# A change to a kernel

A Trainium2 kernel in Tile for eight cores. Each change is traced through the code before it is run; then its result is given, and at the end why.

## The reference

~~~python
import jax, jax.numpy as jnp
from jax import lax
import numpy as np
D_MODEL = 1024
BATCH = 1
SEQ = 1024
DEPTH = 1
N_Q_HEADS = 8
N_KV_HEADS = 2
HEAD_DIM = 64
Q_GROUP = N_Q_HEADS // N_KV_HEADS
ATT_WIDTH = N_Q_HEADS * HEAD_DIM
KV_WIDTH = N_KV_HEADS * HEAD_DIM
WINDOW = 128
ATT_BLOCK = 128
SGU_WIDTH = D_MODEL // 2
SGU_GROUPS = 8
SGU_GROUP_DIM = SGU_WIDTH // SGU_GROUPS
SGU_CHUNK = 128
N_BRANCHES = 2
IN_WIDTH = ATT_WIDTH + 2 * KV_WIDTH + 2 * SGU_WIDTH + N_BRANCHES * D_MODEL
D_FF = 256 * ((8 * D_MODEL // 3 + 255) // 256)
CONV_WIDTH = 3
NORM_EPS = 1e-6
NEG_INF = -1e30
kernel_name = "hybrid_gated_swa_sgu_convffn"
def rmsnorm(x, gain):
    xf = x.astype(jnp.float32)
    y = xf * lax.rsqrt(jnp.mean(xf * xf, axis=-1, keepdims=True) + NORM_EPS)
    return (y * gain.astype(jnp.float32)).astype(x.dtype)
def alibi_slopes():
    return jnp.exp2(-8.0 * (jnp.arange(N_Q_HEADS, dtype=jnp.float32) + 1.0) / N_Q_HEADS)
def sliding_window_attention(q, k, v, q_gain, k_gain, sinks):
    B, S, _ = q.shape
    nb = S // ATT_BLOCK
    q = rmsnorm(q.reshape(B, S, N_Q_HEADS, HEAD_DIM), q_gain)
    k = rmsnorm(k.reshape(B, S, N_KV_HEADS, HEAD_DIM), k_gain)
    v = v.reshape(B, S, N_KV_HEADS, HEAD_DIM)
    qb = q.reshape(B, nb, ATT_BLOCK, N_KV_HEADS, Q_GROUP, HEAD_DIM)
    def band(t):
        tp = jnp.pad(t, ((0, 0), (ATT_BLOCK, 0), (0, 0), (0, 0)))
        tp = tp.reshape(B, nb + 1, ATT_BLOCK, N_KV_HEADS, HEAD_DIM)
        return jnp.concatenate([tp[:, :-1], tp[:, 1:]], axis=2)
    kb, vb = band(k), band(v)
    scores = jnp.einsum('bnqhgd,bnkhd->bnhgqk', qb, kb,
                        preferred_element_type=jnp.float32) * (HEAD_DIM ** -0.5)
    qi = jnp.arange(ATT_BLOCK)[:, None]
    kj = jnp.arange(2 * ATT_BLOCK)[None, :]
    dist = qi + ATT_BLOCK - kj
    key_pos = jnp.arange(nb)[:, None] * ATT_BLOCK - ATT_BLOCK + kj
    valid = ((dist >= 0) & (dist < WINDOW))[None] & (key_pos >= 0)[:, None, :]
    slopes = alibi_slopes().reshape(N_KV_HEADS, Q_GROUP)
    alibi = -slopes[:, :, None, None] * dist.astype(jnp.float32)[None, None]
    scores = jnp.where(valid[None, :, None, None], scores + alibi[None, None], NEG_INF)
    sink = jnp.broadcast_to(
        sinks.astype(jnp.float32).reshape(1, 1, N_KV_HEADS, Q_GROUP, 1, 1),
        scores.shape[:-1] + (1,))
    probs = jax.nn.softmax(jnp.concatenate([scores, sink], axis=-1), axis=-1)[..., :-1]
    out = jnp.einsum('bnhgqk,bnkhd->bnqhgd', probs.astype(v.dtype), vb)
    return out.reshape(B, S, ATT_WIDTH)
def chunked_spatial_gating(u, v, sgu_gain, w_s, b_s):
    B, S, _ = u.shape
    nc = S // SGU_CHUNK
    u = jax.nn.gelu(u)
    v = rmsnorm(jax.nn.gelu(v), sgu_gain)
    vc = v.reshape(B, nc, SGU_CHUNK, SGU_GROUPS, SGU_GROUP_DIM)
    causal = jnp.tril(jnp.ones((SGU_CHUNK, SGU_CHUNK), dtype=bool))
    w = jnp.where(causal[None], w_s, 0)
    mixed = jnp.einsum('gij,bcjgd->bcigd', w, vc) + b_s.T[:, :, None]
    return u * mixed.reshape(B, S, SGU_WIDTH)
def conv_gated_mlp(h, w_up, conv_w, conv_b, w_down):
    S = h.shape[1]
    z = h @ w_up
    zp = jnp.pad(z, ((0, 0), (CONV_WIDTH - 1, 0), (0, 0)))
    zc = conv_b
    for tap in range(CONV_WIDTH):
        zc = zc + conv_w[tap] * zp[:, tap:tap + S]
    gate, val = jnp.split(zc, 2, axis=-1)
    return (jax.nn.silu(gate) * val) @ w_down
def setup_float32(seed: int = 0) -> dict:
    key = jax.random.key(0)
    ks = jax.random.split(key, 20)
    f32 = jnp.float32
    def nrm(k, shape, scale):
        return jax.random.normal(k, shape, f32) * scale
    return {
        "x": nrm(ks[0], (BATCH, SEQ, D_MODEL), 1.0),
        "mix_norm": 1.0 + nrm(ks[1], (DEPTH, D_MODEL), 0.05),
        "w_in": nrm(ks[2], (DEPTH, D_MODEL, IN_WIDTH), D_MODEL ** -0.5),
        "q_norm": 1.0 + nrm(ks[3], (DEPTH, HEAD_DIM), 0.05),
        "k_norm": 1.0 + nrm(ks[4], (DEPTH, HEAD_DIM), 0.05),
        "sinks": nrm(ks[5], (DEPTH, N_Q_HEADS), 0.5),
        "sgu_norm": 1.0 + nrm(ks[6], (DEPTH, SGU_WIDTH), 0.05),
        "w_s": nrm(ks[7], (DEPTH, SGU_GROUPS, SGU_CHUNK, SGU_CHUNK), SGU_CHUNK ** -0.5),
        "b_s": 1.0 + nrm(ks[8], (DEPTH, SGU_GROUPS, SGU_CHUNK), 0.1),
        "w_oa": nrm(ks[9], (DEPTH, ATT_WIDTH, D_MODEL), ATT_WIDTH ** -0.5),
        "w_ob": nrm(ks[10], (DEPTH, SGU_WIDTH, D_MODEL), SGU_WIDTH ** -0.5),
        "w_out": nrm(ks[11], (DEPTH, D_MODEL, D_MODEL), D_MODEL ** -0.5),
        "ffn_norm": 1.0 + nrm(ks[12], (DEPTH, D_MODEL), 0.05),
        "w_up": nrm(ks[13], (DEPTH, D_MODEL, 2 * D_FF), D_MODEL ** -0.5),
        "conv_w": nrm(ks[14], (DEPTH, CONV_WIDTH, 2 * D_FF), CONV_WIDTH ** -0.5),
        "conv_b": nrm(ks[15], (DEPTH, 2 * D_FF), 0.02),
        "w_down": nrm(ks[16], (DEPTH, D_FF, D_MODEL), D_FF ** -0.5),
    }
def reference_float32(x, mix_norm, w_in, q_norm, k_norm, sinks, sgu_norm, w_s, b_s,
              w_oa, w_ob, w_out, ffn_norm, w_up, conv_w, conv_b, w_down):
    splits = (ATT_WIDTH,
              ATT_WIDTH + KV_WIDTH,
              ATT_WIDTH + 2 * KV_WIDTH,
              ATT_WIDTH + 2 * KV_WIDTH + SGU_WIDTH,
              ATT_WIDTH + 2 * KV_WIDTH + 2 * SGU_WIDTH,
              ATT_WIDTH + 2 * KV_WIDTH + 2 * SGU_WIDTH + D_MODEL)
    for l in range(DEPTH):
        h = rmsnorm(x, mix_norm[l])
        proj = h @ w_in[l]
        q, k, v, su, sv, g_a, g_b = jnp.split(proj, splits, axis=-1)
        y_att = sliding_window_attention(q, k, v, q_norm[l], k_norm[l], sinks[l])
        y_sgu = chunked_spatial_gating(su, sv, sgu_norm[l], w_s[l], b_s[l])
        merged = (jax.nn.sigmoid(g_a) * (y_att @ w_oa[l])
                  + jax.nn.sigmoid(g_b) * (y_sgu @ w_ob[l]))
        x = x + merged @ w_out[l]
        x = x + conv_gated_mlp(rmsnorm(x, ffn_norm[l]), w_up[l], conv_w[l], conv_b[l], w_down[l])
    return x
_drawn_inputs = setup_float32
def setup_float32(seed=0):
    import zlib
    import numpy as np
    out = dict(_drawn_inputs(seed))
    spreads = {}
    factors = {'q_norm': 7.881, 'k_norm': 8.0, 'sinks': 200.0, 'sgu_norm': 4.398, 'conv_b': 4.12}
    for name, (base, spread) in spreads.items():
        noise = np.random.default_rng([zlib.crc32(name.encode()), seed]).standard_normal(out[name].shape)
        drawn = base * np.exp(spread * noise) if base else spread * noise
        out[name] = __import__('jax').numpy.asarray(drawn.astype(out[name].dtype))
    for name, factor in factors.items():
        out[name] = (out[name] * factor).astype(out[name].dtype)
    return out
def setup_inputs():
    return {k: jnp.asarray(v).astype(jnp.bfloat16) for k, v in setup_float32(0).items()}
def reference(**inputs):
    out = reference_float32(**{k: v.astype(jnp.float32) for k, v in inputs.items()})
    return jax.tree.map(lambda v: v.astype(jnp.bfloat16), out)
~~~

## The kernel

This version passes the check below.

~~~python
import numpy as np
import ml_dtypes
from concourse import bass, mybir
from concourse.kernels.custom_comms.operand import get_peer_info
from concourse.libnrt import ArmIdentity
G = [list(range(8))]
ARMS = [ArmIdentity(k, n=128) for k in range(128)]
PA = {a.logical: a.pa for a in ARMS}
BF = mybir.dt.bfloat16
F32 = mybir.dt.float32
A = mybir.AluOpType
AF = mybir.ActivationFunctionType
AX = mybir.AxisListType
NFF = 11
LIM = 4
FLIM = 4
DLIM = 8
CH = [(0, 256), (256, 512), (512, 768), (768, 1024)]
def bc(ap, dim, n):
    shape = list(ap.shape)
    shape[dim] = n
    return ap.broadcast_to(shape)
def input_shard_spec():
    return {"x": (None, ("core_a", "core_b"), None)}
def _consts():
    bf = ml_dtypes.bfloat16
    i = np.arange(128)
    m_own = (i[:, None] <= i[None, :]).astype(np.float32)
    big = np.concatenate([m_own, 1.0 - m_own], 1)
    slopes = 2.0 ** -(np.arange(8) + 1.0)
    feat = np.zeros((8, 128, 22))
    for c in range(8):
        for b in range(2):
            for h in range(4):
                s = slopes[c % 2 * 4 + h]
                feat[c, :, (b * 4 + h) * 2] = -s * (b * 128 + i)
                feat[c, :, (b * 4 + h) * 2 + 1] = s
        for b in range(3):
            feat[c, :, 16 + b * 2] = 1.0
            feat[c, :, 17 + b * 2] = -1e30 if c < 2 and b == 0 else i + (b - 1) * 128.0
    mask = (i[None, :] <= i[:, None]).astype(np.int32)
    ind = np.zeros((4, 2, 128))
    for g in range(4):
        ind[g, g // 2, (g % 2) * 64:(g % 2) * 64 + 64] = 1.0
    return big.astype(bf), feat.reshape(1024, 22).astype(bf), mask, ind.reshape(4, 256).astype(bf)
def kernel(tc, ins, outs):
    nc = tc.nc
    out = outs[0]
    big_h, feat_h, mask_h, ind_h = _consts()
    big_d = nc.inline_tensor(big_h, name="c_big")
    feat_d = nc.inline_tensor(feat_h, name="c_feat")
    mask_d = nc.inline_tensor(mask_h, name="c_mask")
    ind_d = nc.inline_tensor(ind_h, name="c_ind")
    x = ins["x"][0]
    w_in = ins["w_in"][0].rearrange("(a p) f -> p a f", p=128)
    w_oa = ins["w_oa"][0].rearrange("(a p) f -> p a f", p=128)
    w_ob = ins["w_ob"][0].rearrange("(a p) f -> p a f", p=128)
    w_o = ins["w_out"][0].rearrange("(a p) f -> p a f", p=128)
    w_up = ins["w_up"][0].rearrange("(a p) f -> p a f", p=128)
    w_dn = ins["w_down"][0].rearrange("(a p) f -> p a f", p=128)
    phalf = nc.tensor.partition_id() % 2
    pother = (phalf + 1) % 2
    vhalf = nc.vector.partition_id() % 2
    vother = (vhalf + 1) % 2
    E = mybir.EngineType
    SYNC = mybir.DependencyInfo(mybir.DependencyClass.Sync, mybir.DependencyReason.SCHED_ONLY)
    with tc.sbuf_pool(name="sb", bufs=1) as sb, tc.sbuf_pool(name="wp", bufs=21) as wp, \
            tc.psum_pool(name="ps", bufs=8) as ps:
        def bank(dt=F32, n=512):
            return ps.tile([128, n], dt, name="bank", tag="bank")
        loads = []
        def ld(out, in_, lim=LIM):
            i = nc.sync.dma_start(out=out, in_=in_)
            if len(loads) >= lim:
                tc.add_manual_dep(i.ins, loads[-lim].ins.name, SYNC, reason="bounded queue")
            loads.append(i)
        def wtile(shape):
            return wp.tile(shape, BF, name="wchunk", tag="wchunk")
        def ld_cols(src, off, dyn=None):
            t = wtile([128, 8, 256])
            sl = bass.ds(dyn + off, 256) if dyn is not None else slice(off, off + 256)
            for k in range(2):
                ld(t[:, k * 4:(k + 1) * 4, :], src[:, k * 4:(k + 1) * 4, sl])
            return t
        wz = sb.tile([128, 512], BF, name="wz")
        nc.vector.memset(wz[:], 0.0)
        xs = [sb.tile([128, 1024], BF, name=f"x{b}") for b in range(2)]
        xs.insert(0, None)
        win = {}
        big = sb.tile([128, 256], BF, name="big")
        ident = sb.tile([128, 128], BF, name="ident")
        ld(xs[1][:], x[0:128, :])
        prm0 = sb.tile([8, 128], BF, name="prm0")
        nc.sync.dma_start(out=prm0[:], in_=ins["mix_norm"][0].rearrange("(a f) -> a f", f=128))
        ld(xs[2][:], x[128:256, :])
        m_own = big[:, 0:128]
        m_prev = big[:, 128:256]
        win["kv"] = ld_cols(w_in, 512)
        pid = nc.sync.partition_id()
        half = pid % 2
        other = (half + 1) % 2
        prm1 = sb.tile([8, 128], BF, name="prm1")
        prm = sb.tile([NFF, 8, 128], BF, name="prm")
        nc.gpsimd.memset(ident[:], 0.0)
        nc.gpsimd.affine_select(out=ident[:], in_=ident[:], compare_op=A.not_equal, fill=1.0, base=0,
                                pattern=[[-1, 128]], channel_multiplier=1)
        gqk = sb.tile([64, 2], BF, name="gqk")
        mask = sb.tile([128, 128], mybir.dt.int32, name="mask")
        ind = sb.tile([4, 2, 128], BF, name="ind")
        cw = ins["conv_w"][0].rearrange("t (v h i f) -> (t v) h i f", v=2, h=2, f=128)
        cb = ins["conv_b"][0].rearrange("(v h i f) -> v h i f", v=2, h=2, f=128)
        win["q"] = ld_cols(w_in, 0, half * 256)
        feat = sb.tile([128, 22], BF, name="feat")
        nc.sync.dma_start(out=feat[:], in_=feat_d[bass.ds(pid * 128, 128), :])
        snk = sb.tile([128, 4], BF, name="snk")
        nc.sync.dma_start(out=snk[:], in_=bc(ins["sinks"][:, bass.ds(half * 4, 4)], 0, 128))
        win["sv"] = ld_cols(w_in, 1280, half * 256)
        win["su"] = ld_cols(w_in, 768, half * 256)
        nc.sync.dma_start(out=big[:], in_=big_d[:, :])
        nc.sync.dma_start(out=mask[:], in_=mask_d[:, :])
        wsr = sb.tile([128, 4, 128], BF, name="wsr")
        ld(wsr[:], ins["w_s"][0][bass.ds(half * 4, 4)].rearrange("g i j -> i g j"))
        sgg = sb.tile([128, 256], BF, name="sgg")
        xo2 = sb.tile([128, 1024], BF, name="xo2")
        nc.sync.dma_start(out=sgg[:], in_=bc(ins["sgu_norm"][:, bass.ds(half * 256, 256)], 0, 128))
        bsp = sb.tile([4, 2, 128], BF, name="bsp")
        for b in range(2):
            nc.sync.dma_start(out=bsp[:, b, :], in_=ins["b_s"][0][bass.ds(half * 4, 4), :])
        for s, c in ((0, 0), (0, 1), (1, 0), (1, 1)):
            win["g", s, c] = ld_cols(w_in, 1792 + s * 1024 + c * 256, half * 512)
        wab = []
        for src in (w_oa, w_ob):
            t = wtile([128, 4, 512])
            for k, hs in enumerate((half, other)):
                ld(t[:, k * 2:k * 2 + 2, :], src[:, bass.ds(hs * 2, 2), bass.ds(half * 512, 512)])
            wab.append(t)
        wo = []
        for n in range(2):
            t = wtile([128, 4, 512])
            for k in range(2):
                ld(t[:, k * 2:k * 2 + 2, :], w_o[:, bass.ds(half * 4 + k * 2, 2), n * 512:(n + 1) * 512])
            wo.append(t)
        xo = sb.tile([128, 1024], BF, name="xo")
        ld(xo[:], x[bass.ds(half * 128, 128), :])
        nc.sync.dma_start(out=prm[:, 0:6, :], in_=cw[:, bass.ds(half, 1)].rearrange("g o i f -> (o i) g f"))
        nc.sync.dma_start(out=prm[:, 6:8, :], in_=cb[:, bass.ds(half, 1)].rearrange("g o i f -> (o i) g f"))
        wup_of = {}
        for j in range(6):
            nt = min(2, NFF - j * 2)
            for v in range(2):
                t = wtile([128, 8, 256])
                off = v * 2816 + j * 256
                for k in range(4):
                    ld(t[:, k * 2:k * 2 + 2, 0:128 * nt], w_up[:, k * 2:k * 2 + 2, bass.ds(half * 1408 + off, 128 * nt)], FLIM if j < 5 else DLIM)
                for i in range(nt):
                    wup_of[v, j * 2 + i] = t[:, :, i * 128:(i + 1) * 128]
        wd = {}
        for j in range(6):
            k0, k1 = j * 2, min(j * 2 + 2, NFF)
            t = wtile([128, 2, 1024])
            for k in range(k0, k1):
                for n in range(2):
                    ld(t[:, k - k0:k - k0 + 1, n * 512:(n + 1) * 512], w_dn[:, bass.ds(half * NFF + k, 1), n * 512:(n + 1) * 512], DLIM)
                wd[k] = t[:, k - k0, :]
        gsr = sb.tile([128, 2], F32, name="gsr")
        yl = sb.tile([128, 2, 2, 256], BF, name="yl")
        yr = sb.tile([128, 2, 2, 256], BF, name="yr")
        xr = sb.tile([128, 2, 512], BF, name="xr")
        hr = sb.tile([128, 8, 128], BF, name="hr")
        kva = sb.tile([128, 3, 132], BF, name="kva")
        nc.gpsimd.memset(kva[:, 0, 0:128], 0.0)
        rrp = sb.tile([128, 128], F32, name="rrp")
        hal = sb.tile([128, 2, 16], BF, name="hal")
        dr = sb.tile([128, 4, 256], BF, name="dr")
        evs = [sb.tile([128, 8, b - a], BF, name=f"ev{i}") for i, (a, b) in enumerate(CH)]
        nc.gpsimd.memset(hal[:], 0.0)
        nhalf = sb.tile([128, 8], F32, name="nhalf")
        nc.gpsimd.memset(nhalf[:], -0.5)
        eps4 = sb.tile([128, 1], F32, name="eps4")
        nc.gpsimd.memset(eps4[:], 4e-6)
        ones = sb.tile([128, 128], BF, name="ones")
        nc.gpsimd.memset(ones[:], 1.0)
        onesf = sb.tile([128, 128], F32, name="onesf")
        nc.gpsimd.memset(onesf[:], 1.0)
        epsc = sb.tile([128, 2], F32, name="epsc")
        nc.gpsimd.memset(epsc[:], 1e-6)
        def lnexp(dst, src, scale, bias):
            nc.scalar.activation(dst, src, AF.Ln, scale=scale, bias=bias)
            nc.scalar.activation(dst, dst, AF.Exp, scale=-0.5)
        def rstd(dst, src, eps):
            n = 1
            for d in list(dst.shape)[1:]:
                n *= d
            nc.gpsimd.tensor_scalar(dst, src, eps, None, A.add)
            nc.gpsimd.tensor_tensor(dst, dst, nhalf[:, 0:n], A.pow)
        with tc.collective(replica_groups=G,
                           shared_outs=[gsr[:], kva[:, 0, 0:128], yr[:, 0], yr[:, 1], xr[:, 0], xr[:, 1], hr[:], rrp[:], hal[:, 0], hal[:, 1], dr[:, 0], dr[:, 1], dr[:, 2], dr[:, 3]]
                           + [e[:] for e in evs],
                           sems=14 + len(CH)) as cc, \
                tc.manual_schedule(engines={E.PE, E.Activation, E.DVE, E.Pool, E.SP}):
            s_gs, s_ya, s_ys, s_x0, s_x1, s_h0, s_ho, s_hp = cc.sems[0:8]
            s_d = cc.sems[8:12]
            s_r = cc.sems[12]
            s_kv = cc.sems[13]
            s_o = cc.sems[14:]
            def send(arm, to, dst, src, sem):
                info = get_peer_info(arm.pa, PA[to])
                cc.remote_dma(dst, src, remote_sem=sem, pid=info.peer_pid,
                              routing_id=info.peer_routing_id, dma_engine_mask=info.peer_dma_mask)
            def inc(src, dst):
                return bin(get_peer_info(PA[src], PA[dst]).peer_dma_mask).count("1")
            def pair_send(dst, src, sem):
                for arm in tc.SwitchCoreId(n=128, engines=[E.Pool]):
                    send(arm, arm.logical ^ 1, dst, src, sem)
            hx = sb.tile([128, 2, 8, 128], BF, name="hx")
            pv = sb.tile([128, 112], F32, name="pv")
            msq = sb.tile([128, 2], F32, name="msq")
            ssx = sb.tile([128, 2, 2], F32, name="ssx")
            rx = sb.tile([128, 2], F32, name="rx")
            hxn = sb.tile([128, 2, 8, 128], BF, name="hxn")
            def stats(b):
                xt = xs[b]
                sq = sb.tile([128, 1024], BF, name="scr", tag="scr", bufs=2)
                nc.scalar.activation(sq[:, 0:512], xt[:, 0:512], AF.Square, accum_out=ssx[:, 0, b - 1:b])
                nc.vector.scalar_tensor_tensor(sq[:, 512:1024], xt[:, 512:1024], 1.0, xt[:, 512:1024], A.mult, A.mult, accum_out=ssx[:, 1, b - 1:b])
            pts = {}
            def transp(b):
                pts[b] = []
                for a, e in ((0, 5), (5, 8)):
                    pt = bank(BF, 128 * (e - a))
                    pts[b].append(pt)
                    for c in range(a, e):
                        nc.tensor.transpose(pt[:, (c - a) * 128:(c - a + 1) * 128], xs[b][:, c * 128:(c + 1) * 128], ident[:])
            def evac(b):
                nc.vector.tensor_tensor(hx[:, b - 1, 0:5, :], pts[b][0][:].rearrange("p (a t) -> p a t", a=5),
                                        bc(pv[:, 0:5].unsqueeze(2), 2, 128), A.mult)
                for c in range(5, 8):
                    nc.scalar.activation(hx[:, b - 1, c, :], pts[b][1][:, (c - 5) * 128:(c - 4) * 128], AF.Identity, scale=pv[:, c:c + 1])
            nc.scalar.preload_act_table_set("natural_log_exp_and_others")
            wb = bank()
            def warm(n):
                for i in range(n):
                    nc.tensor.matmul(wb[:], wz[:, 0:128], wz[:], start=True, stop=True)
            nc.tensor.matmul(wb[:, 0:128], wz[:, 0:128], wz[:, bass.ds(phalf * 128, 128)], start=True, stop=True)
            pT = bank(BF, 128)
            nc.gpsimd.dma_start(out=prm1[:], in_=ins["ffn_norm"][0].rearrange("(a f) -> a f", f=128))
            nc.gpsimd.dma_start(out=gqk[:, 0:1], in_=ins["q_norm"][0].rearrange("(d o) -> d o", o=1))
            nc.gpsimd.dma_start(out=gqk[:, 1:2], in_=ins["k_norm"][0].rearrange("(d o) -> d o", o=1))
            nc.gpsimd.dma_start(out=ind[:], in_=ind_d[:, :].rearrange("g (t c) -> g t c", t=2))
            warm(2)
            nc.tensor.transpose(pT[:, 0:8], prm0[:], ident[0:8, 0:8])
            stats(1)
            nc.vector.tensor_copy(pv[:, 0:8], pT[:, 0:8])
            transp(1)
            transp(2)
            warm(1)
            evac(1)
            stats(2)
            evac(2)
            nc.vector.tensor_tensor(msq[:], ssx[:, 0], ssx[:, 1], A.add)
            KV = bank()
            wkv = win["kv"][:].rearrange("p k (c h d) -> p k c h d", c=2, h=2)
            def kv(b):
                for k in range(8):
                    nc.tensor.matmul(KV[:, b * 128:(b + 1) * 128], hx[:, b - 1, k, :], wkv[:, k, :, bass.ds(phalf, 1), :], start=k == 0, stop=k == 7)
            def qproj(b):
                Q = bank()
                for k in range(8):
                    nc.tensor.matmul(Q[:, 0:256], hx[:, b, k, :], win["q"][:, k, :], start=k == 0, stop=k == 7)
                return Q
            kv(1)
            kv(2)
            lnexp(rx[:], msq[:], 1.0 / 1024, epsc[:, 0:1])
            dg = sb.tile([128, 2, 128], F32, name="dg")
            nc.vector.tensor_tensor(dg[:], bc(ident[:].unsqueeze(1), 1, 2), bc(rx[:].unsqueeze(2), 2, 128), A.mult)
            Q0 = qproj(0)
            RX = bank()
            nc.tensor.matmul(RX[:, 0:256], onesf[:], dg[:].rearrange("p b t -> p (b t)"), start=True, stop=True)
            Q1 = qproj(1)
            rxs = sb.tile([128, 2, 128], F32, name="rxs")
            nc.scalar.copy(rxs[:].rearrange("p b t -> p (b t)"), RX[:, 0:256])
            epq = sb.tile([128, 2], F32, name="epq")
            nc.gpsimd.tensor_scalar(epq[:], msq[:], 1e-6 / 1024, 1e-12, A.mult, A.add)
            def xnorm(eng, b, a, e):
                eng.tensor_tensor(hxn[:, b, a:e, :], hx[:, b, a:e, :], bc(rxs[:, b].unsqueeze(1), 1, e - a), A.mult)
            qa = sb.tile([128, 8, 66], BF, name="qa")
            nc.gpsimd.tensor_copy(qa[:, :, 64:66], feat[:, 0:16].rearrange("p (h e) -> p h e", h=8))
            nc.gpsimd.tensor_copy(kva[:, :, 128:130], feat[:, 16:22].rearrange("p (c e) -> p c e", c=3))
            qsc = sb.tile([66, 1], F32, name="qsc")
            nc.gpsimd.memset(qsc[:], 1.0)
            nc.gpsimd.tensor_tensor(qsc[0:64, :], gqk[:, 0:1], gqk[:, 1:2], A.mult)
            nc.gpsimd.tensor_scalar(qsc[0:64, :], qsc[0:64, :], 0.125, None, A.mult)
            snf = sb.tile([128, 4], F32, name="snf")
            nsn = sb.tile([128, 4], F32, name="nsn")
            nc.gpsimd.tensor_copy(snf[:], snk[:])
            nc.gpsimd.tensor_scalar(nsn[:], snk[:], -1.0, None, A.mult)
            xnorm(nc.gpsimd, 1, 4, 8)
            nc.gpsimd.tensor_scalar(sgg[:], sgg[:], 512.0 ** 0.5, None, A.mult)
            xnorm(nc.vector, 0, 0, 8)
            xnorm(nc.vector, 1, 0, 4)
            kv4 = KV[:, 128:384].rearrange("p (j c d) -> p j c d", j=2, c=2)
            qk = sb.tile([128, 10], F32, name="qk")
            ksq = sb.tile([128, 2, 64], F32, name="ksq")
            nc.scalar.activation(ksq[:], kv4[:, :, 0, :], AF.Square)
            q4s = [Q[:, 0:256].rearrange("p (h d) -> p h d", h=4) for Q in (Q0, Q1)]
            qsqs = []
            for b in range(2):
                qsq = sb.tile([128, 4, 64], F32, name="scr", tag="scr", bufs=2)
                nc.scalar.activation(qsq[:], q4s[b], AF.Square)
                qsqs.append(qsq)
            nc.vector.tensor_reduce(qk[:, 8:10], ksq[:], AX.X, A.add)
            for b in range(2):
                nc.vector.tensor_reduce(qk[:, b * 4:b * 4 + 4], qsqs[b][:], AX.X, A.add)
            nc.vector.scalar_tensor_tensor(qk[:, 8:10], epq[:], 64.0, qk[:, 8:10], A.mult, A.add)
            nc.vector.scalar_tensor_tensor(qk[:, 0:8].rearrange("p (b h) -> p b h", b=2), bc(epq[:].unsqueeze(2), 2, 4), 64.0,
                                           qk[:, 0:8].rearrange("p (b h) -> p b h", b=2), A.mult, A.add)
            nc.vector.tensor_tensor(kva[:, 1:3, 0:64], kv4[:, :, 1, :], bc(rx[:].unsqueeze(2), 2, 64), A.mult)
            lnexp(qk[:], qk[:], 1.0 / 64, 0.0)
            nc.vector.tensor_tensor(kva[:, 1:3, 64:128], kv4[:, :, 0, :], bc(qk[:, 8:10].unsqueeze(2), 2, 64), A.mult)
            for arm in tc.SwitchCoreId(n=128, engines=[E.Pool]):
                L = arm.logical
                if L % 8 < 6:
                    send(arm, L + 2, kva[:, 0, 0:128], kva[:, 2, 0:128], s_kv)
                if L % 8 > 1:
                    cc.wait_inc(s_kv, inc(L - 2, L), acquire=[kva[:, 0, 0:128]])
            for b in range(2):
                nc.vector.tensor_tensor(qa[:, b * 4:b * 4 + 4, 0:64], q4s[b], bc(qk[:, b * 4:b * 4 + 4].unsqueeze(2), 2, 64), A.mult)
            SV = bank()
            def svproj(b):
                for k in range(8):
                    nc.tensor.matmul(SV[:, b * 256:(b + 1) * 256], hx[:, b, k, :], win["sv"][:, k, :], start=k == 0, stop=k == 7)
            svproj(0)
            svproj(1)
            UT = bank()
            for t in range(2):
                for k in range(8):
                    nc.tensor.matmul(UT[:, t * 256:(t + 1) * 256], win["su"][:, k, t * 128:(t + 1) * 128], hxn[:, 0:2, k, :],
                                     start=k == 0, stop=k == 7)
            wT = sb.tile([128, 4, 128], BF, name="wT")
            wTp = bank(BF, 512)
            for g in range(4):
                nc.tensor.transpose(wTp[:, g * 128:(g + 1) * 128], wsr[:, g, :], ident[:])
            nc.vector.tensor_tensor(wT[:], wTp[:].rearrange("p (g i) -> p g i", g=4), bc(m_own.unsqueeze(1), 1, 4), A.mult)
            qT = sb.tile([66, 8, 128], BF, name="qT")
            for g in range(2):
                qTp = bank(BF, 512)
                for hh in range(4):
                    nc.tensor.transpose(qTp[0:66, hh * 128:(hh + 1) * 128], qa[:, g * 4 + hh, :], ident[:])
                nc.vector.tensor_scalar(qT[:, g * 4:g * 4 + 4, :].rearrange("p h t -> p (h t)"), qTp[0:66, :], qsc[:], None, A.mult)
            kTp = bank(BF, 384)
            for j in range(3):
                nc.tensor.transpose(kTp[0:66, j * 128:(j + 1) * 128], kva[:, j, 64:130], ident[:])
            kT = sb.tile([66, 3, 128], BF, name="kT")
            nc.vector.tensor_copy(kT[:].rearrange("p j t -> p (j t)"), kTp[0:66, :])
            gv = sb.tile([128, 2, 256], F32, name="gv")
            gss = sb.tile([128, 2], F32, name="gss")
            gsq = sb.tile([128, 2, 256], F32, name="scr", tag="scr", bufs=2)
            for b in range(2):
                nc.scalar.activation(gv[:, b, :], SV[:, b * 256:(b + 1) * 256], AF.Gelu_apprx_tanh, scale=rx[:, b:b + 1])
            for b in range(2):
                nc.scalar.activation(gsq[:, b, :], gv[:, b, :], AF.Square, accum_out=gss[:, b:b + 1])
            pair_send(gsr[:], gss[:], s_gs)
            uT = sb.tile([128, 512], BF, name="uT")
            nc.scalar.activation(uT[:], UT[:], AF.Gelu_apprx_tanh)
            nc.scalar.preload_act_table_set("exp_and_others")
            tg = [sb.tile([128, 4, 256], F32, name=f"tg{s}") for s in range(2)]
            gps = {}
            def gates(s, c, ts=(0, 1)):
                if ts[0] == 0:
                    gps[s, c] = bank()
                for t in ts:
                    for k in range(8):
                        nc.tensor.matmul(gps[s, c][:, t * 256:(t + 1) * 256], win["g", s, c][:, k, t * 128:(t + 1) * 128], hxn[:, 0:2, k, :],
                                         start=k == 0, stop=k == 7)
            def gtanh(s, c):
                nc.scalar.activation(tg[s][:, c * 2:c * 2 + 2, :].rearrange("p c t -> p (c t)"), gps[s, c][:], AF.Tanh, scale=0.5)
            negm = sb.tile([128, 8], F32, name="negm")
            den = sb.tile([128, 8], F32, name="den")
            es = sb.tile([128, 8], F32, name="es")
            rec = sb.tile([128, 8], F32, name="rec")
            P = sb.tile([128, 8, 128], BF, name="P")
            sps = []
            gates(0, 0)
            for b in range(2):
                sp = bank()
                so = bank()
                sps.append((sp, so))
                for hh in range(4):
                    nc.tensor.matmul(sp[:, hh * 128:(hh + 1) * 128], qT[:, b * 4 + hh, :], kT[:, b, :], start=True, stop=True)
                    nc.tensor.matmul(so[:, hh * 128:(hh + 1) * 128], qT[:, b * 4 + hh, :], kT[:, b + 1, :], start=True, stop=True)
            for b in range(2):
                sp, so = sps[b]
                hs = slice(b * 4, b * 4 + 4)
                sp3 = sp[:].rearrange("p (h t) -> p h t", h=4)
                nc.vector.copy_predicated(sp3, bc(mask[:].unsqueeze(1), 1, 4), so[:].rearrange("p (h t) -> p h t", h=4))
                mx = sb.tile([128, 4], F32, name=f"mx{b}")
                nc.vector.tensor_reduce(mx[:], sp3, AX.X, A.max)
                nc.vector.scalar_tensor_tensor(negm[:, hs], mx[:], -1.0, nsn[:], A.mult, A.min)
                nc.vector.tensor_tensor(es[:, hs], snf[:], negm[:, hs], A.add)
                for hh in range(4):
                    h = b * 4 + hh
                    nc.scalar.activation(P[:, h, :], sp[:, hh * 128:(hh + 1) * 128], AF.Exp, bias=negm[:, h:h + 1], accum_out=den[:, h:h + 1])
                nc.scalar.activation(es[:, hs], es[:, hs], AF.Exp)
            gtanh(0, 0)
            gates(0, 1)
            cc.wait_inc(s_gs, 16, acquire=[gsr[:]])
            grs = sb.tile([128, 2], F32, name="grs")
            nc.gpsimd.tensor_tensor(grs[:], gss[:], gsr[:], A.add)
            rstd(grs[:], grs[:], 512e-6)
            vn = sb.tile([128, 2, 256], BF, name="vn")
            for b in range(2):
                nc.vector.scalar_tensor_tensor(vn[:, b, :], gv[:, b, :], grs[:, b:b + 1], sgg[:], A.mult, A.mult)
            for b in range(2):
                hs = slice(b * 4, b * 4 + 4)
                nc.vector.tensor_tensor(den[:, hs], den[:, hs], es[:, hs], A.add)
                nc.vector.reciprocal(rec[:, hs], den[:, hs])
                nc.vector.tensor_tensor(P[:, hs, :], P[:, hs, :], bc(rec[:, hs].unsqueeze(2), 2, 128), A.mult)
            gtanh(0, 1)
            gates(1, 0)
            gtanh(1, 0)
            mp = bank()
            for t in range(2):
                nc.tensor.matmul(mp[:, t * 256:(t + 1) * 256], ind[:, t, :], bsp[:], start=t == 0, stop=False, skip_group_check=True)
            for t in range(2):
                for b in range(2):
                    for par in range(2):
                        g = t * 2 + par
                        nc.tensor.matmul(mp[par * 64:(par + 1) * 64, t * 256 + b * 128:t * 256 + (b + 1) * 128],
                                         vn[:, b, g * 64:(g + 1) * 64], wT[:, g, :], start=False, stop=True, skip_group_check=True)
            PTb = [bank(BF, 512), bank(BF, 512)]
            PTo = sb.tile([128, 8, 128], BF, name="PTo")
            PTv = sb.tile([128, 8, 128], BF, name="PTv")
            def ptrans(b):
                for h in range(b * 4, b * 4 + 4):
                    nc.tensor.transpose(PTb[b][:, (h - b * 4) * 128:(h - b * 4 + 1) * 128], P[:, h, :], ident[:])
            def pmask(b):
                hs = slice(b * 4, b * 4 + 4)
                nc.vector.tensor_tensor(PTo[:, hs], PTb[b][:].rearrange("p (h t) -> p h t", h=4), bc(m_own.unsqueeze(1), 1, 4), A.mult)
                nc.vector.tensor_tensor(PTv[:, hs], PTb[b][:].rearrange("p (h t) -> p h t", h=4), bc(m_prev.unsqueeze(1), 1, 4), A.mult)
            ptrans(0)
            gates(1, 1, (0,))
            pmask(0)
            nc.vector.tensor_tensor(yl[:, 1].rearrange("p t i -> p (t i)"), mp[:], uT[:], A.mult)
            pair_send(yr[:, 1], yl[:, 1], s_ys)
            ptrans(1)
            pmask(1)
            gates(1, 1, (1,))
            gtanh(1, 1)
            yp = bank()
            for b in range(2):
                for par in range(2):
                    o = yp[par * 64:(par + 1) * 64, b * 256:(b + 1) * 256]
                    for j, pt in enumerate((PTv, PTo)):
                        nc.tensor.matmul(o, kva[:, b + j, 0:64], pt[:, b * 4 + par:b * 4 + 4:2, :],
                                         start=j == 0, stop=j == 1, skip_group_check=True)
            nc.vector.tensor_copy(yl[:, 0].rearrange("p t (b i) -> p b t i", b=2), yp[:].rearrange("p (b t i) -> p b t i", b=2, t=2))
            pair_send(yr[:, 0], yl[:, 0], s_ya)
            nc.vector.tensor_scalar(xo2[:], xo[:], 2.0, None, A.mult)
            id05 = sb.tile([128, 128], BF, name="id05")
            nc.gpsimd.tensor_scalar(id05[:], ident[:], 0.5, None, A.mult)
            mT = sb.tile([128, 2, 4, 128], BF, name="mT")
            blocks = ((pother, vother), (phalf, vhalf))
            yv = [t[:].rearrange("p s k (b i) -> p s k b i", b=2) for t in (yl, yr)]
            mm = {}
            def merge(s, j, rem):
                if not rem:
                    mm[s, j] = bank()
                for c in range(4):
                    for k in range(2):
                        nc.tensor.matmul(mm[s, j][:, c * 128:(c + 1) * 128], wab[s][:, rem * 2 + k, c * 128:(c + 1) * 128],
                                         yv[rem][:, s, k, bass.ds(blocks[j][0], 1), :],
                                         start=(not rem) and c == 0 and k == 0, stop=rem == 1 and k == 1, skip_group_check=True)
            zz = {}
            def gated(s, j):
                z = sb.tile([128, 4, 1, 128], F32, name="mz", tag="mz", bufs=4)
                tgv = tg[s][:].rearrange("p c (b i) -> p c b i", b=2)[:, :, bass.ds(blocks[j][1], 1), :]
                nc.vector.scalar_tensor_tensor(z[:], tgv, 1.0, mm[s, j][:].rearrange("p (c o i) -> p c o i", c=4, o=1), A.add, A.mult)
                zz[s, j] = z[:].rearrange("p c o i -> p (c o i)")
            for j in range(2):
                merge(1, j, 0)
            cc.wait_inc(s_ys, 16, acquire=[yr[:, 1]])
            for j in range(2):
                merge(1, j, 1)
                gated(1, j)
            merge(0, 0, 0)
            cc.wait_inc(s_ya, 16, acquire=[yr[:, 0]])
            merge(0, 0, 1)
            gated(0, 0)
            nc.vector.tensor_tensor(mT[:, 0].rearrange("p c t -> p (c t)"), zz[0, 0], zz[1, 0], A.add)
            for rem in range(2):
                merge(0, 1, rem)
            gated(0, 1)
            nc.vector.tensor_tensor(mT[:, 1].rearrange("p c t -> p (c t)"), zz[0, 1], zz[1, 1], A.add)
            xsn = sb.tile([128, 2, 512], BF, name="xsn")
            OC = ((0, 4), (4, 6), (6, 8))
            ow = []
            for a, b in OC:
                om = bank(F32, (b - a) * 128)
                for c in range(a, b):
                    nc.tensor.matmul(om[:, (c - a) * 128:(c - a + 1) * 128], xo2[:, c * 128:(c + 1) * 128], ident[:],
                                     start=c == a, stop=False, skip_group_check=True)
                ow.append(om)
            for n in range(2):
                om = bank()
                for c in range(4):
                    for k in range(4):
                        nc.tensor.matmul(om[:, c * 128:(c + 1) * 128], wo[n][:, k, c * 128:(c + 1) * 128], mT[:, 0, k, :],
                                         start=c == 0 and k == 0, stop=k == 3, skip_group_check=True)
                nc.scalar.copy(xsn[:, n], om[:])
                pair_send(xr[:, n], xsn[:, n], (s_x0, s_x1)[n])
            x2b = hxn[:, 0]
            sq2 = sb.tile([128, 8, 128], BF, name="scr", tag="scr", bufs=2)
            hraw = hxn[:, 1]
            def v3(om, a, b):
                return om[:].rearrange("p (a t) -> p a t", a=b - a)
            def ownmm(n):
                a, b = OC[n]
                for c in range(a, b):
                    for k in range(4):
                        nc.tensor.matmul(ow[n][:, (c - a) * 128:(c - a + 1) * 128], wo[c // 4][:, k, c % 4 * 128:(c % 4 + 1) * 128], mT[:, 1, k, :],
                                         start=False, stop=False, skip_group_check=True)
            def recv(n):
                a, b = OC[n]
                if n < 2:
                    cc.wait_inc((s_x0, s_x1)[n], 16, acquire=[xr[:, n]])
                nc.tensor.matmul(ow[n][:], ident[:], xr[:, a // 4, a % 4 * 128:(a % 4 + b - a) * 128], start=False, stop=True, skip_group_check=True)
            def gained(n):
                a, b = OC[n]
                nc.vector.tensor_tensor(hraw[:, a:b, :], v3(ow[n], a, b), bc(pv[:, 8 + a:8 + b].unsqueeze(2), 2, 128), A.mult)
            cT = bank(BF, 128)
            for g in range(8):
                nc.tensor.transpose(cT[:, g * 12:g * 12 + NFF], prm[:, g, :], ident[0:NFF, 0:NFF])
            nc.tensor.transpose(cT[:, 96:104], prm1[:], ident[0:8, 0:8])
            nc.scalar.copy(pv[:, 8:16], cT[:, 96:104])
            nc.scalar.copy(pv[:, 16:112].rearrange('p (g i) -> p g i', g=8)[:, :, 0:NFF], cT[:, 0:96].rearrange('p (g i) -> p g i', g=8)[:, :, 0:NFF])
            ownmm(0)
            ownmm(1)
            recv(0)
            ownmm(2)
            nc.scalar.preload_act_table_set("abs_reciprocal_sqrt_and_small")
            gained(0)
            nc.scalar.activation(sq2[:, 0:4, :], v3(ow[0], 0, 4), AF.Square)
            recv(1)
            recv(2)
            rb = bank(F32, 128)
            def colsum(a, b):
                for c in range(a, b):
                    nc.tensor.matmul(rb[:], ones[:], sq2[:, c, :], start=c == 0, stop=c == 7)
            nc.scalar.activation(sq2[:, 4:6, :], v3(ow[1], 4, 6), AF.Square)
            gained(2)
            nc.scalar.activation(sq2[:, 6:8, :], v3(ow[2], 6, 8), AF.Square)
            gained(1)
            gT = sb.tile([128, 2, NFF, 128], BF, name="gT")
            zs = {}
            EARLY = 3
            def up_own(v, i, k0, k1):
                if k0 == 0:
                    zs[v, i] = bank()
                for k in range(k0, k1):
                    nc.tensor.matmul(zs[v, i][:, 132:260], wup_of[v, i][:, k, :], hraw[:, k, :], start=k == 0, stop=k == 7)
            def zscale(v, i):
                nc.vector.tensor_tensor(zs[v, i][:, 132:260], zs[v, i][:, 132:260], rr[:], A.mult)
            up_own(0, 0, 0, 4)
            up_own(1, 0, 0, 4)
            colsum(0, 8)
            up_own(0, 0, 4, 8)
            up_own(1, 0, 4, 8)
            for n in range(2):
                nc.scalar.copy(x2b[:, OC[n][0]:OC[n][1], :], v3(ow[n], *OC[n]))
            rr = sb.tile([128, 128], F32, name="rr")
            nc.scalar.activation(rr[:], rb[:], AF.Abs_reciprocal_sqrt, scale=1.0 / 1024, bias=eps4[:, 0:1])
            H = sb.tile([128, 8, 260], BF, name="H")
            hl = sb.tile([128, 16], BF, name="hl")
            nc.vector.tensor_tensor(hl[:].rearrange("p (a t) -> p a t", a=8), hraw[:, :, 126:128], bc(rr[:, 126:128].unsqueeze(1), 1, 8), A.mult)
            for arm in tc.SwitchCoreId(n=128, engines=[E.Pool]):
                L = arm.logical
                r = L % 8
                send(arm, L ^ 1, hr[:], hraw, s_h0)
                send(arm, L ^ 1, rrp[:], rr[:], s_r)
                if r % 2 == 0:
                    send(arm, L + 1, hal[:, 1], hl[:], s_ho)
                    nc.gpsimd.tensor_copy(hal[:, 0], hl[:])
                elif r < 7:
                    send(arm, L + 1, hal[:, 1], hl[:], s_ho)
                    send(arm, L + 2, hal[:, 0], hl[:], s_hp)
                if r > 0:
                    cc.wait_inc(s_ho, inc(L - 1, L), acquire=[hal[:, 1]])
                if r > 1 and r % 2 == 1:
                    cc.wait_inc(s_hp, inc(L - 2, L), acquire=[hal[:, 0]])
            nc.scalar.copy(x2b[:, 6:8, :], v3(ow[2], 6, 8))
            for i in range(1, EARLY):
                for v in range(2):
                    up_own(v, i, 0, 8)
            up_own(0, 3, 0, 8)
            nc.scalar.preload_act_table_set("silu_and_others")
            def h_own(a):
                nc.vector.tensor_tensor(H[:, a:a + 4, 132:260], hraw[:, a:a + 4, :], bc(rr[:].unsqueeze(1), 1, 4), A.mult)
            zscale(0, 0)
            zscale(1, 0)
            h_own(0)
            zscale(0, 1)
            zscale(1, 1)
            cc.wait_inc(s_h0, 16, acquire=[hr[:]])
            cc.wait_inc(s_r, 16, acquire=[rrp[:]])
            for eng, a, b in ((nc.gpsimd, 5, 8), (nc.vector, 0, 2), (nc.vector, 2, 5)):
                eng.tensor_tensor(H[:, a:b, 2:130], hr[:, a:b, :], bc(rrp[:].unsqueeze(1), 1, b - a), A.mult)
            for s in range(2):
                nc.vector.tensor_copy(H[:, :, s * 130:s * 130 + 2], hal[:, s].rearrange("p (a t) -> p a t", a=8))
            zscale(0, 2)
            zscale(1, 2)
            zscale(0, 3)
            h_own(4)
            def up(v, i):
                n = 132 if (v, i) in zs else 260
                if n == 260:
                    zs[v, i] = bank()
                for k in range(8):
                    nc.tensor.matmul(zs[v, i][:, 0:n], wup_of[v, i][:, k, :], H[:, k, 0:n], start=k == 0, stop=k == 7)
            def conv(i):
                cv = []
                for v in range(2):
                    z = zs[v, i][:, 0:260].rearrange("p (s t) -> p s t", s=2)
                    c = 16 + v * 12 + i
                    t0 = sb.tile([128, 2, 128], F32, name=f"t0{v}", tag=f"t0{v}", bufs=3)
                    nc.scalar.activation(t0[:], z[:, :, 2:130], AF.Identity, bias=pv[:, c + 72:c + 72 + 1],
                                         scale=pv[:, c + 48:c + 48 + 1])
                    nc.vector.scalar_tensor_tensor(t0[:], z[:, :, 1:129], pv[:, c + 24:c + 24 + 1], t0[:], A.mult, A.add)
                    nc.vector.scalar_tensor_tensor(t0[:], z[:, :, 0:128], pv[:, c:c + 1], t0[:], A.mult, A.add)
                    cv.append(t0)
                return cv
            def glu(i, cv):
                sg = sb.tile([128, 2, 128], F32, name="sg", tag="sg", bufs=2)
                nc.scalar.activation(sg[:], cv[0][:], AF.Silu)
                nc.gpsimd.tensor_tensor(gT[:, :, i, :], sg[:], cv[1][:], A.mult)
            prev = None
            for i in range(NFF):
                for v in range(2):
                    up(v, i)
                cv = conv(i)
                if prev is not None:
                    glu(i - 1, prev)
                prev = cv
            glu(NFF - 1, prev)
            dsn = sb.tile([128, 4, 256], BF, name="dsn")
            pb = {}
            def part(ci, k0, k1):
                a, b = CH[ci]
                if k0 == 0:
                    pb[ci] = bank(F32, b - a)
                for k in range(k0, k1):
                    nc.tensor.matmul(pb[ci][:], gT[:, 0, k, :], wd[k][:, a:b], start=k == 0, stop=k == NFF - 1)
                if k1 == NFF:
                    nc.scalar.copy(dsn[:, ci], pb[ci][:])
                    pair_send(dr[:, ci], dsn[:, ci], s_d[ci])
            yts = {}
            def own(ci):
                a, b = CH[ci]
                o = bank(F32, b - a)
                for c in range(a // 128, b // 128):
                    nc.tensor.matmul(o[:, c * 128 - a:c * 128 - a + 128], x2b[:, c, :], id05[:], start=c * 128 == a, stop=False, skip_group_check=True)
                for k in range(NFF):
                    nc.tensor.matmul(o[:], gT[:, 1, k, :], wd[k][:, a:b], start=False, stop=k == NFF - 1, skip_group_check=True)
                cc.wait_inc(s_d[ci], 16, acquire=[dr[:, ci]])
                yt = sb.tile([128, b - a], BF, name=f"yt{ci}")
                nc.vector.tensor_tensor(yt[:], o[:], dr[:, ci], A.add)
                yts[ci] = yt
            def deliver(cis):
                for arm in tc.SwitchCoreId(n=128, engines=[E.Pool, E.SP]):
                    L = arm.logical
                    r = L % 8
                    for ci in cis:
                        a, b = CH[ci]
                        if r > 0:
                            send(arm, L - r, evs[ci][:, r, :], yts[ci][:], s_o[ci])
                        else:
                            cc.wait_inc(s_o[ci], sum(inc(L + j, L) for j in range(1, 8)), acquire=[evs[ci][:]])
                            nc.sync.dma_start(out=out[0][0:128, a:b], in_=yts[ci][:])
                            nc.sync.dma_start(out=out[0].rearrange("(r p) f -> p r f", r=8)[:, 1:8, a:b], in_=evs[ci][:, 1:8, :])
            part(0, 0, NFF - 2)
            part(1, 0, NFF - 2)
            part(0, NFF - 2, NFF)
            part(1, NFF - 2, NFF)
            part(2, 0, NFF)
            own(0)
            deliver((0,))
            part(3, 0, NFF)
            for ci in range(1, 4):
                own(ci)
            deliver((1, 2, 3))
~~~

## The check

Each version is built for the chip and then run in the instruction-level simulator with its race detector on. The run must end, and the outputs must be finite and agree with the reference within bounds. A version can fail by a data race, a semaphore race, a deadlock, NaN or inf, wrong values, a read of memory that it has not written, or a refusal by the build. The simulator fills memory that was never written with NaN and refuses most reads of bytes that still belong to an earlier tile. Tile gives a tile its slot at its first write; tiles of one tag take their slots in the order in which the code first writes them, while other ready work may be reordered; a deadlock over slots is found when the kernel is built.

## Change 1, to the kernel above

~~~diff
--- before.py
+++ after.py
@@ -294,29 +294,30 @@
             nsn = sb.tile([128, 4], F32, name="nsn")
             nc.gpsimd.tensor_copy(snf[:], snk[:])
             nc.gpsimd.tensor_scalar(nsn[:], snk[:], -1.0, None, A.mult)
-            xnorm(nc.gpsimd, 1, 4, 8)
-            nc.gpsimd.tensor_scalar(sgg[:], sgg[:], 512.0 ** 0.5, None, A.mult)
-            xnorm(nc.vector, 0, 0, 8)
-            xnorm(nc.vector, 1, 0, 4)
+            xnorm(nc.gpsimd, 1, 3, 8)
             kv4 = KV[:, 128:384].rearrange("p (j c d) -> p j c d", j=2, c=2)
-            qk = sb.tile([128, 10], F32, name="qk")
+            kr = sb.tile([128, 2], F32, name="kr")
+            qr = sb.tile([128, 8], F32, name="qr")
             ksq = sb.tile([128, 2, 64], F32, name="ksq")
             nc.scalar.activation(ksq[:], kv4[:, :, 0, :], AF.Square)
+            nc.vector.tensor_reduce(kr[:], ksq[:], AX.X, A.add)
+            nc.vector.scalar_tensor_tensor(kr[:], epq[:], 64.0, kr[:], A.mult, A.add)
+            xnorm(nc.vector, 0, 0, 8)
+            lnexp(kr[:], kr[:], 1.0 / 64, 0.0)
+            nc.vector.tensor_tensor(kva[:, 1:3, 0:64], kv4[:, :, 1, :], bc(rx[:].unsqueeze(2), 2, 64), A.mult)
+            nc.vector.tensor_tensor(kva[:, 1:3, 64:128], kv4[:, :, 0, :], bc(kr[:].unsqueeze(2), 2, 64), A.mult)
+            xnorm(nc.vector, 1, 0, 3)
             q4s = [Q[:, 0:256].rearrange("p (h d) -> p h d", h=4) for Q in (Q0, Q1)]
             qsqs = []
             for b in range(2):
                 qsq = sb.tile([128, 4, 64], F32, name="scr", tag="scr", bufs=2)
                 nc.scalar.activation(qsq[:], q4s[b], AF.Square)
                 qsqs.append(qsq)
-            nc.vector.tensor_reduce(qk[:, 8:10], ksq[:], AX.X, A.add)
-            for b in range(2):
-                nc.vector.tensor_reduce(qk[:, b * 4:b * 4 + 4], qsqs[b][:], AX.X, A.add)
-            nc.vector.scalar_tensor_tensor(qk[:, 8:10], epq[:], 64.0, qk[:, 8:10], A.mult, A.add)
-            nc.vector.scalar_tensor_tensor(qk[:, 0:8].rearrange("p (b h) -> p b h", b=2), bc(epq[:].unsqueeze(2), 2, 4), 64.0,
-                                           qk[:, 0:8].rearrange("p (b h) -> p b h", b=2), A.mult, A.add)
-            nc.vector.tensor_tensor(kva[:, 1:3, 0:64], kv4[:, :, 1, :], bc(rx[:].unsqueeze(2), 2, 64), A.mult)
-            lnexp(qk[:], qk[:], 1.0 / 64, 0.0)
-            nc.vector.tensor_tensor(kva[:, 1:3, 64:128], kv4[:, :, 0, :], bc(qk[:, 8:10].unsqueeze(2), 2, 64), A.mult)
+            for b in range(2):
+                nc.vector.tensor_reduce(qr[:, b * 4:b * 4 + 4], qsqs[b][:], AX.X, A.add)
+            qr3 = qr[:].rearrange("p (b h) -> p b h", b=2)
+            nc.vector.scalar_tensor_tensor(qr3, bc(epq[:].unsqueeze(2), 2, 4), 64.0, qr3, A.mult, A.add)
+            lnexp(qr[:], qr[:], 1.0 / 64, 0.0)
             for arm in tc.SwitchCoreId(n=128, engines=[E.Pool]):
                 L = arm.logical
                 if L % 8 < 6:
@@ -324,7 +325,7 @@
                 if L % 8 > 1:
                     cc.wait_inc(s_kv, inc(L - 2, L), acquire=[kva[:, 0, 0:128]])
             for b in range(2):
-                nc.vector.tensor_tensor(qa[:, b * 4:b * 4 + 4, 0:64], q4s[b], bc(qk[:, b * 4:b * 4 + 4].unsqueeze(2), 2, 64), A.mult)
+                nc.vector.tensor_tensor(qa[:, b * 4:b * 4 + 4, 0:64], q4s[b], bc(qr[:, b * 4:b * 4 + 4].unsqueeze(2), 2, 64), A.mult)
             SV = bank()
             def svproj(b):
                 for k in range(8):
@@ -347,11 +348,6 @@
                 for hh in range(4):
                     nc.tensor.transpose(qTp[0:66, hh * 128:(hh + 1) * 128], qa[:, g * 4 + hh, :], ident[:])
                 nc.vector.tensor_scalar(qT[:, g * 4:g * 4 + 4, :].rearrange("p h t -> p (h t)"), qTp[0:66, :], qsc[:], None, A.mult)
-            kTp = bank(BF, 384)
-            for j in range(3):
-                nc.tensor.transpose(kTp[0:66, j * 128:(j + 1) * 128], kva[:, j, 64:130], ident[:])
-            kT = sb.tile([66, 3, 128], BF, name="kT")
-            nc.vector.tensor_copy(kT[:].rearrange("p j t -> p (j t)"), kTp[0:66, :])
             gv = sb.tile([128, 2, 256], F32, name="gv")
             gss = sb.tile([128, 2], F32, name="gss")
             gsq = sb.tile([128, 2, 256], F32, name="scr", tag="scr", bufs=2)
@@ -380,7 +376,13 @@
             rec = sb.tile([128, 8], F32, name="rec")
             P = sb.tile([128, 8, 128], BF, name="P")
             sps = []
-            gates(0, 0)
+            gates(0, 0, (0,))
+            kTp = bank(BF, 384)
+            for j in range(3):
+                nc.tensor.transpose(kTp[0:66, j * 128:(j + 1) * 128], kva[:, j, 64:130], ident[:])
+            kT = sb.tile([66, 3, 128], BF, name="kT")
+            nc.vector.tensor_copy(kT[:].rearrange("p j t -> p (j t)"), kTp[0:66, :])
+            gates(0, 0, (1,))
             for b in range(2):
                 sp = bank()
                 so = bank()
~~~

### Trace

1. Hunks in order.
 - Hunk 1a: the Pool `xnorm` on block 1 changes from k-range 4..8 to 3..8. The line `nc.gpsimd.tensor_scalar(sgg[:], sgg[:], 512.0 ** 0.5, None, A.mult)` goes. The Vector `xnorm` pieces move, and the second becomes 0..3.
 - Hunk 1b: `qk` [128,10] F32 is split into `kr` [128,2] and `qr` [128,8]. The k statistics are reduced, biased and put through `lnexp` before the q squares.
 - Hunk 1c: both `kva[:, 1:3, ...]` writes move ahead of the q statistics.
 - Hunk 2: the `qa` scaling reads `qr` instead of `qk`.
 - Hunk 3: the `kTp`/`kT` block is removed from after the `qT` loop.
 - Hunk 4: `gates(0, 0)` is split into `(0,)` and `(1,)`, with the `kTp`/`kT` block between them. Tag `bank` therefore sees gps[0,0] before kTp.

2. Coverage of `hxn`. Block 0 is written 0..8 on Vector. Block 1 is written 0..3 on Vector and 3..8 on Pool, which together give the eight k slices once each. Readers of these normalised values are `UT` and `gates`, both later. The `xnorm` calls leave nothing unwritten and write no slice twice.

3. Who writes `kr` before its reads? `tensor_reduce(kr[:], ksq[:], AX.X, A.add)` reduces [128,2,64] to [128,2]. The next line adds 64·epq in place, `lnexp` makes it an inverse root on ScalarE, and the k multiply reads it as [128,2,1] broadcast to 64. `epq` is written by Pool earlier in the code. The values equal those of the former `qk[:, 8:10]`. F32 throughout; `kv4` is the sole PSUM tensor input of each Vector multiply.

4. `qr`: two reductions write columns 0..4 and 4..8, then `qr3` as [128,2,4] takes `bc(epq[:].unsqueeze(2), 2, 4)`, which is also [128,2,4]. `lnexp` follows, and `qa` reads `qr[:, b*4:b*4+4]`. No remaining line names `qk`: the `qa` line was its last user and hunk 2 renames it.

5. Can ScalarE and VectorE now wait on each other? ScalarE order: ksq square, kr Ln and Exp, two qsq squares, qr Ln and Exp. VectorE order: kr reduce, kr add, xnorm block 0, kva v, kva k, xnorm block 1, qr reduces, qr add, qa. kr Ln waits for the kr add, whose only ScalarE need is the earlier ksq. kva k waits for kr Exp; the qr reduces wait for the squares, which need nothing from later VectorE work. Every edge runs forward.

6. The `scr` tag (bufs=2) keeps its sequence: sq, sq, qsq, qsq, gsq, sq2. The qsq tiles take over the sq slots, last used in `stats`. gsq is written after the qr reductions in dependency order. This is not a cycle.

7. The Pool send of `kva[:, 2, 0:128]` reads both halves of kva, v and k, produced by the two moved multiplies, which still precede the send. `s_kv` keeps its increment count and wait; ranks 0 and 1 neither wait nor receive, as their zeroed slice comes from the memset. The semaphore arithmetic is unaltered.

8. Bank order with 8 slots, taken as a ring: wb, pT, four pts, KV and Q0 fill slots 0..7. RX takes wb's, Q1 pT's, SV, UT, wTp and qTp0 the four pts slots, qTp1 KV's. Then gps[0,0] takes Q0's (last read by `qa`), kTp RX's (last read by the rxs copy), sp0 Q1's, so0 SV's, sp1 UT's, so1 wTp's, gps[0,1] qTp0's. Does any release depend on later work? Q0 and Q1 are released by `qa`, which the qT transposes already required. SV and UT are released by the Gelu activations, which stand before on ScalarE and need only SV, rx and UT. wTp is released by the wT multiply. All these readers precede the new writers in code, so the slot order has no cycle.

9. Bank sharing inside gps[0,0]: the `(0,)` half writes columns 0..256 and finishes with stop at k=7. The `(1,)` half starts with `start=k == 0`, clearing the bank's bits but not the data, as the Trainium skill's PSUM page states. The first half is complete, so its sums survive. `if ts[0] == 0` allocates once; `(1,)` finds the tile by key. kTp lives in another bank.

10. `kT` is written by the Vector copy before the `sp`/`so` matmuls that read `kT[:, b, :]` and `kT[:, b + 1, :]`. The transposes read `kva[:, j, 64:130]` for j=0..2. Columns 128..130 come from the `feat` copy, columns 64..128 from the receive or the memset for j=0 and from the moved multiply for j=1,2. All are written earlier.

11. Now the removed `sgg` line: does anything replace it? Hunk offsets are +0, +1, +1, -4: hunk 1 adds one line, hunk 2 none, hunk 3 removes five. They are consistent with the hunks printed, and none of these carries the scaling. Hunk 1's added lines contain no `sgg`, and hunk 4's contain none either.

12. What depended on it? `grs` is gss+gsr, the sum of squares over all 512 features. Then `rstd(grs[:], grs[:], 512e-6)` gives (sum + 512·1e-6)^-0.5, which equals (mean+eps)^-0.5 divided by sqrt(512). `vn` multiplies `gv`, `grs` and `sgg`. The missing sqrt(512) ≈ 22.63 was exactly in `sgg`. With plain gain in `sgg`, vn is 22.63 times too small. `wT` comes from `wsr` with a 0/1 mask, and `mp` adds `bsp` unscaled, so nothing later restores the factor.

13. Size of the effect: `sgu_norm` is about 4.4, so normalised v is of order 4. The weights have spread 128^-0.5, so the mixed term is of order 3 mid-chunk against a bias near 1. Dropping it to about 0.13 removes most of `mixed`. y_sgu passes through `w_ob`, a gate near 0.5 and `w_out`, then adds to x of order 1 and feeds the FFN. The error is of order the output, far past bf16 rounding. All values stay finite.

14. Weighing: the moved statistics, the bank order and the split gates close. The lost gain factor is certain on every schedule and on every core. `sgg` itself is written by its DMA, so its read is of defined bytes and no earlier failure was found. The forecast is finite but wrong output.

Verdict before the run: it gives wrong values (chance of passing: 3 in 100).

### Result

The version gave wrong values.

~~~text
AssertionError: relative error 6.900832e-01 > 2e-2
assert 0.6900832236271517 < 0.02
~~~

## Trying a fix

Steps 11 and 12 found this fault: the removed `sgg` line carried `512.0 ** 0.5`, so `vn` comes out about 22.6 times too small. The message's relative error, 6.900832e-01 against the bound 2e-2, is finite and large, as step 13 expects. The repair supplies that factor once, before `vn` reads `sgg`.

~~~diff
--- before.py
+++ after.py
@@ -296,4 +296,5 @@
             nc.gpsimd.tensor_scalar(nsn[:], snk[:], -1.0, None, A.mult)
             xnorm(nc.gpsimd, 1, 3, 8)
+            nc.gpsimd.tensor_scalar(sgg[:], sgg[:], 512.0 ** 0.5, None, A.mult)
             kv4 = KV[:, 128:384].rearrange("p (j c d) -> p j c d", j=2, c=2)
             kr = sb.tile([128, 2], F32, name="kr")
~~~

The Pool line scales `sgg` once, after its DMA and before the `vn` multiplies, so `vn` regains the full root-mean-square normalisation. It takes no new tile, bank or semaphore, and both sides of the dependency are tracked. The remaining risk is a second fault hidden by the wrong values, in the moved k statistics, the split `gates(0, 0)` or the later `kTp` bank; the trace closes each of these, so a pass is likely. Chance of passing: 95 in 100.

The patched version passed the check.

The pass confirms that the missing factor was the fault and that no second one stood behind it in the simulator; the patched version was not run on a chip. The patch takes back only the deletion of the scaling line: the moved statistics, the split `gates(0, 0)` and the later `kTp` stay, though no run tested any of them alone. The factor could equally be applied at `grs`, after `rstd`.

## Why change 1 failed

The rule comes from the code's own arithmetic: where an inverse root is taken of a sum and that of the mean is meant, the square root of the element count must be restored once, at any factor of the product or at a later linear step before a term that does not carry the factor is added. In the passing kernel the Pool scaling of `sgg` did that, placed among the `xnorm` calls that the change moved. A chip would compute the same wrong product, since the missing factor is plain arithmetic; that was not run.

The trace in hindsight. The forecast was right, by the real cause. Steps 11 and 12 decided it, and both hold.

Step 5 is false where it says of the kr add "whose only ScalarE need is the earlier ksq". The add also reads `epq`, which comes through `msq` from `ssx[:, 0]`, written by ScalarE's Square in `stats`. Those squares are earlier on ScalarE, so there is still no cycle.

The patched version keeps the moved statistics, the split gates and the later `kTp`, so its pass settles those doubts, taken together, for the simulator.

To carry over. When a hunk moves a group of lines and deletes a constant scaling among them, look for that scaling in the added lines, and follow the constant to its counterpart, here a sum of squares used without dividing by 512.
